# A change to a kernel

A Trainium2 kernel in raw Bass. Each change is traced through the code before it is run; then its result is given, and at the end why.

## The inputs

From the reference program:

~~~python
D_MODEL = 1024
BATCH = 1
SEQ = 256
DEPTH = 1
MEM_LEN = 256
EPS = 1e-6
S5_WIDTH = 512
S5_GROUP = 16
S5_GROUPS = S5_WIDTH // S5_GROUP
S5_STATE = 64
SGU_WIDTH = 1024
SGU_HEADS = 8
SGU_HEAD_DIM = SGU_WIDTH // SGU_HEADS
CHUNK = 128
XATTN_HEADS = 4
XATTN_HEAD_DIM = D_MODEL // XATTN_HEADS
D_FF = ((8 * D_MODEL // 3 + 255) // 256) * 256
OFF_U = S5_WIDTH
OFF_V = OFF_U + SGU_WIDTH
OFF_GA = OFF_V + SGU_WIDTH
OFF_GB = OFF_GA + D_MODEL
IN_COLS = OFF_GB + D_MODEL
DEPTH_2 = 2
GRID_W = 64
CTX_LEN = 256
HEAD_DIM = 64
BRANCH_WIDTH = D_MODEL // 2
FOURIER_GROUP_DIM = 64
FOURIER_GROUPS = BRANCH_WIDTH // FOURIER_GROUP_DIM
CONV_WIDTH = BRANCH_WIDTH
CONV_KERNEL = 31
GQA_Q_HEADS = BRANCH_WIDTH // HEAD_DIM
GQA_GROUP = 4
GQA_KV_HEADS = GQA_Q_HEADS // GQA_GROUP
DIFF_QK_DIM = HEAD_DIM
DIFF_V_DIM = 2 * HEAD_DIM
DIFF_HEADS = BRANCH_WIDTH // DIFF_V_DIM
N_BRANCH = 4
FFN_HIDDEN = -(-8 * D_MODEL // (3 * 256)) * 256
ROPE_BASE = 10000.0
Q_BLOCK = 128
LN_EPS = 1e-5
def setup_inputs(seed=0):
    out = dict(first_inputs(seed))
    for name, value in second_inputs(seed + 1).items():
        if name != "x":
            out[name + "_2"] = value
    return out
def setup_inputs(seed=0):
    import zlib
    import numpy as np
    out = dict(_drawn_inputs(seed))
    spreads = {}
    factors = {'mix_norm_g': 4.762,
     's5_lam_re': 8.0,
     's5_lam_im': 3.506,
     's5_log_step': 3.547,
     's5_b_re': 4.925,
     's5_b_im': 4.935,
     's5_c_re': 4.946,
     's5_c_im': 4.872,
     'sgu_ln_g': 8.0,
     'sgu_ln_b': 8.0,
     'sgu_bias': 7.574,
     'xattn_norm_g': 8.0,
     'mem_norm_g': 8.0,
     'ffn_norm_g': 3.892,
     'norm_mix_2': 8.0,
     'conv_b_2': 8.0,
     'conv_ln_g_2': 8.0,
     'conv_ln_b_2': 8.0,
     'q_norm_2': 8.0,
     'k_norm_2': 8.0,
     'lam_q1_2': 4.222,
     'lam_k1_2': 3.076,
     'lam_q2_2': 3.802,
     'lam_k2_2': 5.47,
     'diff_norm_2': 8.0,
     'norm_ffn_2': 6.851,
     'final_norm_2': 2.904}
    for name, (base, spread) in spreads.items():
        noise = np.random.default_rng([zlib.crc32(name.encode()), seed]).standard_normal(out[name].shape)
        drawn = base * np.exp(spread * noise) if base else spread * noise
        out[name] = __import__('jax').numpy.asarray(drawn.astype(out[name].dtype))
    for name, factor in factors.items():
        out[name] = (out[name] * factor).astype(out[name].dtype)
    return out
~~~

## The kernel

This version passes the check below. Parts that the changes do not touch are left out, as marked.

~~~python
from contextlib import ExitStack
import concourse.bass as bass
from concourse import mybir
import numpy as np
F32 = mybir.dt.float32
F32R = mybir.dt.float32r
ALU = mybir.AluOpType
ACT = mybir.ActivationFunctionType
AX = mybir.AxisListType
P = 128
T = 256
D = 1024
DC = D // P
# ... lines 14 to 16 left out
FC = F // P
# ... lines 18 to 21 left out
MEM_HEADS = 4
# ... lines 23 to 36 left out
    at = 0
# ... lines 38 to 58 left out
BANKS = {"proj0": ((0, 1), (2, 3)), "gate1": ((0,), (1,), (2,), (0,)), "proj1": ((1, 2), (0, 1)),
# ... lines 60 to 66 left out
    at, uses = 0, [0] * 4
# ... lines 68 to 83 left out
def early_order():
    fill = [("zu", 0), ("zu", 1)] + [(name, k) for name in ("mem_k", "mem_v", "zv") for k in range(4)] + [("zu", 2), ("zu", 3)]
# ... lines 86 to 91 left out
    return start, scan, fill[-1:]
# ... lines 93 to 95 left out
DENSE_AT = {x: i for i, x in enumerate([x for x in EARLY if x[0] != "ada"])}
# ... lines 97 to 106 left out
    def __init__(self, first, turn=0):
        self.first, self.turn = first, turn
# ... lines 109 to 114 left out
def build(nc, t, out, consts):
    ctx = ExitStack()
    with ctx:
        def sb(name, shape, dt=F32):
            return ctx.enter_context(nc.sbuf_tensor(name, shape, dt))
        def sem(name):
            return ctx.enter_context(nc.semaphore(name))
        raw = sb("raw", [P, RAW, UNIT])
        over = ExitStack()
        with over:
            s5h = over.enter_context(nc.sbuf_tensor("s5h", [P, 8192], F32))
        w_high = sb("w_high", [P, RAW, UNIT], F32R)
        over = ExitStack()
        with over:
            s5z = over.enter_context(nc.sbuf_tensor("s5z", [P, 4096], F32))
        w_rest = sb("w_rest", [P, REST, UNIT], F32R)
        ahead_of_n = sb("ahead_of_n", [P, 48])
        over = ExitStack()
        with over:
            n_mem = over.enter_context(nc.sbuf_tensor("n_mem", [P, DC, T], F32))
            n_x = over.enter_context(nc.sbuf_tensor("n_x", [P, DC, T], F32))
        n_high = sb("n_high", [P, DC, T], F32R)
        n_rest = sb("n_rest", [P, DC, T], F32R)
        behind_n = sb("behind_n", [P, 208])
        over = ExitStack()
        with over:
            hx = over.enter_context(nc.sbuf_tensor("hx", [P, DC, T], F32))
            hc = over.enter_context(nc.sbuf_tensor("hc", [P, DC, T], F32))
# ... lines 143 to 149 stand in the diff
        over = ExitStack()
        with over:
            ada_rows = over.enter_context(nc.sbuf_tensor("ada_rows", [P, LAYERS, P], F32))
        qd_r = sb("qd_r", [P, T], F32R)
        b_ada = sb("b_ada", [P, LAYERS, 48])
        swap = sb("swap", [P, P])
        dup = sb("dup", [P, 2, P])
        pair_ones = sb("pair_ones", [P, P])
        ones = sb("ones", [P, P])
        masks = sb("masks", [P, 4])
        cols = sb("cols", [P, NVEC])
        cols2 = sb("cols2", [P, 6])
        tapc = sb("tapc", [P, LAYERS, TAPS * HC])
        mod = sb("mod", [P, LAYERS, 96])
        modg = sb("modg", [P, LAYERS, 2, 2, DC])
        silu_c = sb("silu_c", [P, DC, 2])
        flat = sb("flat", [P, 2])
        lam = sb("lam", [P, LAYERS, 8])
        stats = sb("stats", [P, 2, 8])
        soft = sb("soft", [P, 4, 4])
        rstd = sb("rstd", [P, T])
        m = sb("m", [P, DC, T])
        gate = sb("gate", [P, DC, T])
        over = ExitStack()
        with over:
            hid_high = over.enter_context(nc.sbuf_tensor("hid_high", [P, FC, T], F32R))
            hid_rest = over.enter_context(nc.sbuf_tensor("hid_rest", [P, FC, T], F32R))
        over = ExitStack()
        with over:
            b_high = over.enter_context(nc.sbuf_tensor("b_high", [P, HC, T], F32R))
            again = ExitStack()
            with again:
                b_sq = again.enter_context(nc.sbuf_tensor("b_sq", [P, HC, T], F32))
            b_rest = over.enter_context(nc.sbuf_tensor("b_rest", [P, HC, T], F32R))
            again = ExitStack()
            with again:
                work = again.enter_context(nc.sbuf_tensor("work", [P, 9216], F32))
            work_r = over.enter_context(nc.sbuf_tensor("work_r", [P, 9216], F32R))
        over = ExitStack()
        with over:
            b_land = over.enter_context(nc.sbuf_tensor("b_land", [P, 2048], F32))
        over = ExitStack()
        with over:
            s5w = over.enter_context(nc.sbuf_tensor("s5w", [P, 11264], F32))
# ... lines 194 to 202 left out
        zu = work[:, 0:2048].rearrange("p (c t) -> p c t", c=DC)
        zv = work[:, 2048:4096].rearrange("p (a n) -> p a n", a=2)
        o_mem = work[:, 2048:4096].rearrange("p (c t) -> p c t", c=DC)
# ... lines 206 to 209 left out
        sgu_b = kv[:, 4096:5120].rearrange("p (h t) -> p h t", h=SGU_HEADS)
# ... lines 211 to 213 left out
        ln_gb = n_mem[:, :, :].rearrange("p a t -> p (a t)").rearrange("p (a n) -> p a n", a=2)
        par = n_mem[:, :, :].rearrange("p a t -> p (a t)")
        mem_kT = kv[:, 0:2048].rearrange("p (c t) -> p c t", c=DC)
        mem_v = kv[:, 2048:4096].rearrange("p (a n) -> p a n", a=2)
        kdup = kv[:, 0:1024].rearrange("p (h t) -> p h t", h=2)
# ... lines 219 to 229 stand in the diff
        def store_of(key):
            at = STORE[kind_of(key)]
            exps = [work[:, at["exp"] + i * at["step"]:at["exp"] + (i + 1) * at["step"]] for i in range(3)]
            n = 2 * at["step"]
            return exps, [work_r[:, at[x]:at[x] + n].rearrange("p (c q) -> p c q", q=T) for x in ("turned", "turned_rest")]
# ... lines 235 to 239 left out
        yb_high, yb_rest = hid_high[:, 0:DC, :], work_r[:, 2048:4096].rearrange("p (c t) -> p c t", c=DC)
# ... lines 241 to 247 left out
        s5c = kv[:, 5120:5280].rearrange("p (i n) -> p i n", i=5)
        doubled = kv[:, 4096:4608].rearrange("p (i k h n) -> p i k h n", i=2, k=4, h=2)
        squared = kv[:, 4608:4672].rearrange("p (i n) -> p i n", i=2)
# ... lines 251 to 258 left out
        L = ctx.enter_context(nc.psum_tensor("L", [P, 4, 512], F32))
        M = ctx.enter_context(nc.psum_tensor("M", [P, 4, 512], F32))
# ... lines 261 to 264 left out
        high_ready, rest_ready, unit_done = sem("high_ready"), sem("rest_ready"), sem("unit_done")
# ... lines 266 to 276 left out
        bank_free = [sem(f"bank_free{i}") for i in range(4)]
# ... lines 278 to 280 left out
        turned, turned_out = sem("turned"), sem("turned_out")
# ... lines 282 to 296 left out
        probs_T_rest, op_high, op_rest = sem("probs_T_rest"), sem("op_high"), sem("op_rest")
# ... lines 298 to 366 left out
        def after(name, b):
            return BANK_AFTER[name][b]
        def evacuated(eng, name):
            for b in range(4):
                eng.wait_ge(bank_free[b], after(name, b))
        def multiplied(eng, name):
            eng.wait_ge(unit_done, FIRST[name] + COUNT[name])
        FILL = {"mem": (), "diff": (("gate1", 0, 4), ("proj1", 0, 1)),
                "gqa": (("proj1", 1, 2), ("gate3", 0, 4), ("proj3", 0, 2), ("gate2", 0, 2))}
        AHEAD = {"mem": 0, "diff": 0, "gqa": 4}
        def fill_units(key):
            return [(key[:2] + name, k) for name, k0, k1 in FILL[kind_of(key)] for k in range(k0, k1)]
        def quarters_at(key, i):
            units, ahead, n = fill_units(key), AHEAD[kind_of(key)], len(TASKS[key])
            spread = 4 * len(units) - ahead
            at = range(ahead) if i < 0 else range(ahead + spread * i // n, ahead + spread * (i + 1) // n)
# ... lines 383 to 385 left out
        TASKS = {}
        def _tasks():
            g = group = head = 0
            for key, heads, maps in [("mem", MEM_HEADS, 1)] + [(p + k, h, n) for p in ("c0", "x0", "x1")
                                                              for k, h, n in (("diff", DIFF_HEADS, 2), ("gqa", 8, 1))]:
                tasks = []
                for h in range(heads):
                    for qt in range(2):
                        for mp in range(maps):
                            tasks.append(dict(g=g, group=group, head=head, h=h, qt=qt, map=mp,
                                              whole=mp == maps - 1, end=mp == maps - 1 and qt == 1))
# ... lines 397 to 407 left out
        def keys_of(key):
            return (0, T) if key == "mem" else (T, T) if key[0] == "c" else (0, 2 * T)
        def operand(key, what, h):
            k0, nk = keys_of(key)
            kc = slice(k0 // P, (k0 + nk) // P)
            if key == "mem":
                return {"k": mem_kT[:, 2 * h:2 * h + 2, :], "q": zu[:, 2 * h:2 * h + 2, :],
                        "v": mem_v[:, :, 2 * h * P:2 * (h + 1) * P]}[what]
            if kind_of(key) == "gqa":
                return {"k": kdup[:, h // 4, k0:k0 + nk], "q": qk[:, h // 2, :],
                        "v": vrow[:, kc, h // 4 * HEAD:(h // 4 + 1) * HEAD]}[what]
            return {"k": kdT[:, h, k0:k0 + nk], "q": dq[:, h, :], "v": vdrow[:, kc, h * P:(h + 1) * P]}[what]
        def shaped(buf, like):
            if len(like.shape) == 2:
                return buf[:, 0:like.shape[1]]
            return buf[:, 0:like.shape[1] * like.shape[2]].rearrange("p (a n) -> p a n", a=like.shape[1])
        Q_AT = {"mem": (0, 512), "gqa": (3200, 256), "diff": (4480, 256)}
        def split_of(key, what, h):
# ... lines 426 to 432 stand in the diff
                return shaped(buf[:, at + slot * w:at + (slot + 1) * w], like), shaped(work_r[:, q0 + n * qw:q0 + (n + 1) * qw], like)
            return [shaped(buf[:, at + (2 * slot + i) * w:at + (2 * slot + i + 1) * w], like) for i in range(2)]
        SPLITS, NEED = {}, {}
        def _splits():
            done = 0
            for key, tasks in TASKS.items():
                firsts = {x["h"]: i for i, x in reversed(list(enumerate(tasks)))}
# ... lines 440 to 455 stand in the diff
            l, g = grp // 3, grp % 3
            flat_rope = rope[:, :, :].rearrange("p a t -> p (a t)")
            for q in range(4):
                for s in range(2):
                    at = s * 48 + g * 16 + q * 4
# ... lines 461 to 464 left out
        def _(sp):
# ... lines 466 to 477 left out
            sp.dma_start(gate[:, :, :].rearrange("p a t -> p (a t)").rearrange("p (a n) -> p a n", a=2),
                         t["mem"][0].rearrange("(a p) n -> p a n", p=P)).then_inc(mem_in, 16)
            w_in = t["w_in"][0]
            early_from = {"xa": (w_in, 0), "zu": (w_in, HALF), "zv": (w_in, HALF + D),
# ... lines 482 to 520 left out
            def load(u, src, dst=None):
# ... lines 522 to 526 left out
                sp.dma_start(raw[:, slot, :] if dst is None else dst, src).then_inc(landed[slot], 16)
# ... lines 528 to 560 left out
            for p, l in (("c0", 0), ("x0", 0), ("c1", 1), ("x1", 1)):
# ... lines 562 to 574 left out
                other = (hx if p == "c0" else hc)[:, :, :].rearrange("p a t -> p (a t)")
                if p != "x1":
                    sp.wait_ge(h_ready, 7 if p == "c0" else 9)
                    sp.dma_start(spill, other).then_inc(spilled, 16)
# ... lines 579 to 582 left out
                if p != "x1":
                    sp.wait_ge(o_ready, NHEADS[p + "gqa"])
                    sp.wait_ge(spilled, 16 * (FULL_OF[p] + 1))
                    sp.dma_start(other, spill).then_inc(restored, 16)
                load_ffn(p + "ffn_", t["w_ffn1_2"][l], t["w_ffn3_2"][l], t["w_ffn2_2"][l])
        @block.gpsimd
        def _(pool):
# ... lines 590 to 642 left out
            for key in TASKS:
# ... lines 644 to 646 left out
                for at in range(-1, len(TASKS[key])):
                    for what, h, _, done in SPLITS[key, at]:
                        src = operand(key, what, h)
                        high, rest = split_of(key, what, h)
                        pool.wait_ge(op_high, done)
                        nc.gpsimd.tensor_tensor(rest, src, high.bitcast(F32), ALU.subtract).then_inc(op_rest, 1)
        @block.tensor
        def _(pe):
            mm = nc.tensor.matmul
            def begin(u, banks):
                pe.wait_ge(rest_ready, u.count(1))
                for b, n in banks:
                    if not isinstance(n, int) or n > 0:
                        pe.wait_ge(bank_free[b], n)
# ... lines 661 to 678 left out
            def normed_chunk(k):
                return lambda c: pe.wait_ge(n_ready, NREADY[k] + c + 1)
# ... lines 681 to 716 left out
            def cols_linear(name, before={}, chunk=None, start=0, xh=n_high, xr=n_rest):
                def one(u, j, k):
                    if isinstance(j, int) and j in before:
                        before[j]()
                    if chunk is not None and u.first == FIRST[name]:
                        first_unit(u, k, name, chunk, xh, xr)
                    else:
                        cols_unit(u, k, name, xh, xr)
                each_unit(pe, name, one, start)
            def rows_linear(name, before={}):
                def one(u, j, k):
                    if j in before:
                        before[j]()
# ... lines 730 to 738 left out
            def acc_unit(u, xh, xr, at, first, last, halfway=None):
                wh, wr = parts(u, 2)
                for c in range(2):
                    for o in range(DC):
                        if halfway is not None and c == 0 and o == DC // 2:
# ... lines 744 to 749 left out
            def acc_linear(name, xh, xr, before={}):
                first, n = FIRST[name], COUNT[name]
                if 0 in before:
                    before[0]()
                begin(Unit(first), [(b, BANK_USES[name][b]) for b in range(2)])
                def other_banks():
                    for b in range(2, 4):
                        pe.wait_ge(bank_free[b], BANK_USES[name][b])
                acc_unit(Unit(first), xh, xr, 0, True, n == 1, other_banks)
                for k in range(1, n):
                    if k in before:
                        before[k]()
                    begin(Unit(first + k), [])
                    acc_unit(Unit(first + k), xh, xr, 2 * k, False, k == n - 1)
            def turn_tokens(rows_ap, done):
                for b in range(4):
# ... lines 766 to 769 left out
                    ins.then_inc(done, 1)
            rows2 = gate[:, :, :].rearrange("p a t -> p (a t)").rearrange("p (a n) -> p a n", a=2)
            def keep_busy(n):
                for _ in range(n):
                    mm(M[:, 1, 0:T], ones[:, :], dft64[:, :], start=True, stop=True)
            def norm(k, spare=0):
                for c in range(DC):
                    pe.wait_ge(sq_ready, 4 * k + c // 2 + 1)
# ... lines 778 to 784 stand in the diff
                def score(x):
                    if x["g"] >= 2:
                        pe.wait_ge(expd, x["g"] - 1)
                    pe.wait_ge(op_rest, max(NEED[key, "k", x["h"]], NEED[key, "q", x["h"]]))
                    pairs = parts_of(x["h"], x["map"], x["qt"])
                    (kh, kr), (qh, qr) = (split_of(key, what, x["h"]) for what in "kq")
                    for i, (q, kk) in enumerate(pairs):
                        ins = product(score_bank[x["g"] % 2][:, 0:nk], qh[q], qr[q], kh[kk], kr[kk], i == 0, i == len(pairs) - 1)
                    ins.then_inc(scores, 1)
                def score_maps(x, y):
                    if x["g"] >= 2:
                        pe.wait_ge(expd, x["g"])
                    pe.wait_ge(op_rest, max(NEED[key, "k", x["h"]], NEED[key, "q", x["h"]]))
                    (kh, kr), (qh, qr) = (split_of(key, what, x["h"]) for what in "kq")
                    for i, (qq, kk) in enumerate(((qh, kh), (qr, kh), (qh, kr))):
                        for z in (x, y):
                            (q, k), = parts_of(z["h"], z["map"], z["qt"])
# ... lines 802 to 804 left out
                def turn(i, x):
# ... lines 806 to 808 left out
                    if i < 4:
                        pe.wait_ge(bank_free[3], after(before, 3))
# ... lines 811 to 814 left out
                def values(x):
                    pe.wait_ge(probs_T_rest, x["group"] + 1)
                    pe.wait_ge(op_rest, NEED[key, "v", x["h"]])
                    if x["head"]:
                        pe.wait_ge(o_ready, x["head"])
                    if x["h"] in clear:
                        clear[x["h"]]()
                    vh, vr = split_of(key, "v", x["h"])
                    for dst, sl in values_of(x["h"], head_bank):
                        for c in range(nk // P):
                            ins = product(dst, vh[:, c, sl], vr[:, c, sl], th[:, c, :], tr[:, c, :], c == 0, c == nk // P - 1)
                    ins.then_inc(attended, 1)
# ... lines 827 to 833 stand in the diff
                    score(tasks[1])
                for i, x in enumerate(tasks):
                    if i + 2 < len(tasks) and not maps:
                        score(tasks[i + 2])
                    for name, k, q in quarters_at(key, i):
                        quarter_unit(name, k, q)
                    if i + 2 < len(tasks) and maps and i % 2:
                        score_maps(tasks[i + 1], tasks[i + 2])
                    if between is not None:
                        between(i)
# ... lines 844 to 850 left out
            def token_sums(k, bank):
                for c in range(DC):
                    pe.wait_ge(sq_ready, 4 * k + c // 2 + 1)
                    ins = mm(L[:, bank, 0:T], ones[:, :], m[:, c, :], start=c == 0, stop=c == DC - 1)
# ... lines 855 to 861 left out
            def early_cols(x, acts, chunk=None):
                w, bank = early_begin(x)
                if chunk is None:
                    for o in range(2):
                        for c in range(DC):
                            ins = mm(bank[:, o * T:(o + 1) * T], w[:, c, o * P:(o + 1) * P], acts[:, c, :], start=c == 0, stop=c == DC - 1)
                else:
                    for c in range(DC):
                        chunk(c)
                        for o in range(2):
                            ins = mm(bank[:, o * T:(o + 1) * T], w[:, c, o * P:(o + 1) * P], acts[:, c, :],
                                     start=c == 0 and o == 0, stop=c == DC - 1, skip_group_check=True)
                ins.then_inc(early_done, 1)
            def early_rows(x, acts):
                w, bank = early_begin(x)
                for a in range(2):
                    for c in range(DC):
                        ins = mm(bank[:, a * T:(a + 1) * T], acts[:, c, a * P:(a + 1) * P], w[:, c, :], start=c == 0, stop=c == DC - 1)
# ... lines 880 to 892 left out
            def late_modulation(kc, slot, dst, done):
# ... lines 894 to 896 left out
                ins.then_inc(done, 1)
# ... lines 898 to 1025 left out
            cols_linear("gate_a", before=mid_hooks("gate_a"))
            pe.wait_ge(branch_ready, 2)
            acc_linear("proj_a", b_high, b_rest, before=mid_hooks("proj_a"))
            cols_linear("gate_b", before=mid_hooks("gate_b"))
            cols_linear("proj_b", before=mid_hooks("proj_b"), chunk=split_chunk(0), xh=yb_high, xr=yb_rest)
# ... lines 1031 to 1045 stand in the diff
                    pe.wait_ge(late_rows_in, 16 * 8 * 3)
                nc.tensor.transpose(M[:, bank, 0:96], ada_rows[0:96, l, :], ident[0:96, 0:96]).then_inc(mod_turned, 1)
            cols_linear("mem_o", before={1: lambda: turn_modulation(0, 2), 2: lambda: pe.wait_ge(ada_row, ADA_GROUPS)}, chunk=split_chunk(2))
            pe.wait_ge(mod_ready, 1)
            rows_m = m[:, :, :].rearrange("p a t -> p (a t)").rearrange("p (a n) -> p a n", a=2)
            def feed_forward(pre):
                k, next_ = FFN_NORM[pre], NEXT_NORM.get(pre)
                norm(k, 10)
                cols_linear(pre + "ffn_up", chunk=normed_chunk(k))
                if pre == "":
                    pe.wait_ge(ctx_in, 16)
                    turn_tokens(rows_m, turned)
                all_hid = FC // 2 * (HID_OF[pre] + 1)
                before = {0: lambda: pe.wait_ge(hid_ready, all_hid - 1), FC // 2 - 1: lambda: pe.wait_ge(hid_ready, all_hid)}
                if next_:
                    before[6] = lambda: norm(next_)
                acc_linear(pre + "ffn_down", hid_high, hid_rest, before=before)
            feed_forward("")
            for num, (p, l, s) in enumerate(PASSES):
# ... lines 1065 to 1068 left out
                first_chunk = normed_chunk(NORM_OF[p])
                def fourier_heads():
                    evacuated(pe, p + "four")
# ... lines 1072 to 1086 left out
                def turn_v():
                    evacuated(pe, p + "kv")
# ... lines 1089 to 1149 left out
                def head_read(k):
                    pe.wait_ge(o_ready, NHEADS[p + "diff"] - DIFF_HEADS + k)
# ... lines 1152 to 1185 left out
            for b in range(4):
# ... lines 1187 to 1191 left out
                ins.then_inc(turned, 1)
        @block.scalar
        def _(act):
            A = nc.scalar.activation
            def linear(name, one, beside={}, start=0):
                def step(u, j, k):
                    ahead_high(act, u, UNITS)
                    if one is not None:
                        act.wait_ge(unit_done, u.count(1))
                        ins = one(j, k, u)
                        if ins is not None:
                            ins.then_inc(bank_free[k % 4], 1)
                    if isinstance(j, int) and j in beside:
                        beside[j]()
                each_unit(act, name, step, start)
            def out_to(name, dst, func=ACT.Copy, scale=1.0, beside={}, start=0):
                linear(name, lambda j, k, u: A(dst[:, 2 * j:2 * j + 2, :].rearrange("p a t -> p (a t)"), L[:, k % 4, :], func,
                                               scale=scale), beside, start)
# ... lines 1210 to 1212 left out
            def squares_of(k, h):
# ... lines 1214 to 1217 left out
                for b in range(4):
                    if k in BEFORE_NORM:
                        act.wait_ge(bank_free[b], after(BEFORE_NORM[k], b))
# ... lines 1221 to 1230 left out
            def norm(k, h, shift, split=True):
                squares_of(k, h)
                root_of(k)
                if split:
                    highs_of(k, shift)
            def split_high_of(src, sem_, base, scale=1.0, b0=0, b1=4, dst=n_high):
                for b in range(b0, b1):
                    act.wait_ge(sem_, base + b + 1)
                    A(dst[:, 2 * b:2 * b + 2, :], src[:, 2 * b:2 * b + 2, :], ACT.Copy, scale=scale).then_inc(n_high_ready, 1)
            def gate_out(name, k):
# ... lines 1241 to 1243 left out
                bank = BANKS[name[2:]][k][0] if at else k
                A(gate[:, 2 * k:2 * k + 2, :].rearrange("p a t -> p (a t)"), L[:, bank, :], ACT.Tanh,
                  scale=0.5).then_inc(bank_free[bank], 1)
            def unit_ended(name, k, more=True):
                if name[2:6] == "gate":
# ... lines 1249 to 1260 stand in the diff
                            act.wait_ge(attended, x["head"])
                        src = operand(key, what, h)
                        A(split_of(key, what, h)[0], src, ACT.Copy).then_inc(op_high, 1)
                def exponentials(i, x):
                    act.wait_ge(neg_max, x["g"] + 1)
                    if i >= 3:
                        act.wait_ge(probs_T, tasks[i - 3]["group"] + 1)
                    A(exps[i % 3][:, 0:nk], score_bank[x["g"] % 2][:, 0:nk], ACT.Exp, bias=soft[:, x["g"] % 4, 0:1],
                      accum_out=soft[:, x["g"] % 4, 2:3]).then_inc(expd, 1)
                def turned_high(x):
                    act.wait_ge(probs_T, x["group"] + 1)
                    if x["qt"] == 0 and x["head"]:
# ... lines 1273 to 1280 stand in the diff
                    split(i)
                    if i + 1 < len(tasks):
                        exponentials(i + 1, tasks[i + 1])
                    if i and tasks[i - 1]["whole"]:
                        turned_high(tasks[i - 1])
                    for name, k in ended_at(key, i - 1):
                        unit_ended(name, k)
                    if i in beside:
                        beside[i]()
                turned_high(tasks[-1])
                for name, k in ended_at(key, len(tasks) - 1):
                    unit_ended(name, k)
# ... lines 1293 to 1312 left out
            A(rows[:, 9, :], rows[:, 7, :], ACT.Sin, scale=0.5).then_inc(s5_act, 1)
            A(rows[:, 10, :], rows[:, 3, :], ACT.Tanh, scale=0.5).then_inc(s5_act, 1)
# ... lines 1315 to 1322 left out
            for i in range(2):
                for g in range(2):
                    A(cblk[:, i, :, g, :], craw[:, i, :, :], ACT.Copy, scale=masks[:, 2 * i + g:2 * i + g + 1]).then_inc(s5_cblk, 1)
# ... lines 1326 to 1339 left out
            def early(x):
# ... lines 1341 to 1348 left out
                bank = L[:, DENSE_AT[x] % 2, :]
                if name == "zv":
                    A(zv[:, 0, k * T:(k + 1) * T], bank[:, 0:T], ACT.Gelu_apprx_tanh, accum_out=soft[:, 0, k:k + 1])
                    A(zv[:, 1, k * T:(k + 1) * T], bank[:, T:2 * T], ACT.Gelu_apprx_tanh, accum_out=soft[:, 1, k:k + 1]).then_inc(early_out, 1)
# ... lines 1353 to 1358 left out
                A(dst, src, ACT.Gelu_apprx_tanh if name == "zu" else ACT.Copy).then_inc(early_out, 1)
# ... lines 1360 to 1379 left out
            for b in range(8):
# ... lines 1381 to 1389 left out
                if b == 5:
# ... lines 1391 to 1393 left out
                    act.dma_start(kv[:, 4096:5120], t["sgu_bias"].rearrange("o h t -> o (h t)").partition_broadcast(P)).then_inc(sgu_in, 16)
# ... lines 1395 to 1414 left out
            def glu_out(j, k, u):
                for b in range(2):
                    A(ln_square[:, 512 * b:512 * (b + 1)], L[:, b, :], ACT.Sigmoid).then_inc(bank_free[b], 1)
# ... lines 1418 to 1420 left out
            out_to("gate_a", gate, ACT.Sigmoid)
            linear("proj_a", None)
            act.wait_ge(merged, 4)
            out_to("gate_b", gate, ACT.Sigmoid, beside={1: lambda: split_high_of(zu, sgu_out, 0, dst=yb_high)})
            def merged_high(b):
                multiplied(act, "gate_b")
                split_high_of(m, merged, 4, b0=b, b1=b + 1)
            linear("proj_b", None, {b + 1: (lambda b=b: merged_high(b)) for b in range(3)})
            merged_high(3)
            linear("out", None)
# ... lines 1431 to 1439 stand in the diff
            ada_out(5, L[:, 2, :])
            linear("mem_o", None)
            def feed_forward(pre, h, shift):
                norm(FFN_NORM[pre], h, shift)
                if pre == "":
# ... lines 1445 to 1447 left out
                def one(j, k2, u):
# ... lines 1449 to 1451 left out
                    buf = (k2 // 2) % 2
# ... lines 1453 to 1457 left out
                    A(gate[:, 4 * buf:4 * buf + 2, :].rearrange("p a t -> p (a t)"), L[:, k2 % 4, :], ACT.Silu).then_inc(up_act, 1)
                    return None
                first, n = FIRST[pre + "ffn_up"], COUNT[pre + "ffn_up"]
                def step(u, j, k2):
# ... lines 1462 to 1465 left out
                for j in range(4):
                    step(Unit(first + j), j, j)
# ... lines 1468 to 1475 left out
                for j in range(n // 4 * 4, n):
                    step(Unit(first + j), j, j % 4)
                k = NEXT_NORM.get(pre)
                if k is None:
# ... lines 1480 to 1487 left out
            for num, (p, l, s) in enumerate(PASSES):
# ... lines 1489 to 1493 left out
                def doubled_out(num, bank):
                    at = T * PASSES[num][2]
                    act.wait_ge(kd_dup, 2 * num + 2)
                    A(kdup[:, :, at:at + T], M[:, bank, :].rearrange("p (h t) -> p h t", h=2), ACT.Copy).then_inc(kd_dupc, 1)
# ... lines 1498 to 1559 left out
                def head_square(c):
                    act.wait_ge(o_ready, NHEADS[p + "diff"] - 3 + c)
# ... lines 1562 to 1583 left out
                act.wait_ge(o_ready, NHEADS[p + "gqa"])
# ... lines 1585 to 1601 left out
        def _(dve):
# ... lines 1603 to 1608 left out
            def linear(name, one=None, beside={}, start=0, until={}):
                def step(u, j, k):
                    ahead_rest(dve, u, UNITS)
                    if isinstance(j, int) and j in until:
                        until[j]()
                    if one is not None:
                        dve.wait_ge(unit_done, u.count(1))
                        one(j, k, u)
                    if isinstance(j, int) and j in beside:
                        beside[j]()
                each_unit(dve, name, step, start)
            def mean_of(k):
                dve.wait_ge(sum_ready, k + 1)
                V.tensor_scalar(rstd[:, :], M[:, 0, 0:T], 1.0 / D, EPS, ALU.mult, ALU.add).then_inc(ms_ready, 1)
# ... lines 1623 to 1651 left out
            def turn_out(h, base):
                for b in range(4):
                    dve.wait_ge(turned, base + b + 1)
# ... lines 1655 to 1659 left out
            def n_split(src, count, scale=None, b0=0, b1=4, to_high=n_high, to_rest=n_rest):
                for b in range(b0, b1):
                    dve.wait_ge(n_high_ready, count + b + 1)
                    rest, x, high = to_rest[:, 2 * b:2 * b + 2, :], src[:, 2 * b:2 * b + 2, :], to_high[:, 2 * b:2 * b + 2, :].bitcast(F32)
                    if scale is None:
                        V.tensor_tensor(rest, x, high, ALU.subtract).then_inc(m_split, 1)
                    else:
                        V.scalar_tensor_tensor(rest, x, scale, high, ALU.mult, ALU.subtract).then_inc(m_split, 1)
            def merge_unit(name, k):
# ... lines 1669 to 1671 left out
                for x, (bank, used) in enumerate(UNIT_USES[name, k]):
# ... lines 1673 to 1678 left out
                    dve.wait_ge(bank_free[gate_bank], gate_used + 1)
                    V.scalar_tensor_tensor(g if at else mm_, g, 1.0, L[:, bank, :], ALU.add, ALU.mult).then_inc(bank_free[bank], 1)
                    dve.wait_ge(bank_free[bank], used + 1)
# ... lines 1682 to 1690 left out
            def add_to_h(name, h, gain, beside={}):
                def one(j, k, u):
# ... lines 1693 to 1695 left out
                    ins.then_inc(bank_free[k % 4], 1)
                linear(name, one, beside)
                evacuated(dve, name)
                dve.sem_inc(h_ready, 1)
            def merge_rows(name, first, beside={}):
# ... lines 1701 to 1704 left out
                for b in range(5):
                    if b < 4:
                        V.tensor_tensor(pair(m if first else gate, b), pair(gate, b), L[:, b, :], ALU.mult).then_inc(bank_free[b], 1)
                    if b:
                        dve.wait_ge(bank_free[b - 1], after(name, b - 1))
                        if first:
# ... lines 1711 to 1717 stand in the diff
                def negative_max(x):
                    dve.wait_ge(scores, x["g"] + 1)
                    V.tensor_reduce(soft[:, x["g"] % 4, 0:1], score_bank[x["g"] % 2][:, 0:nk], AX.X, ALU.max,
                                    negate=True).then_inc(neg_max, 1)
                def normalise(i, x):
# ... lines 1723 to 1726 left out
                    if negl is None:
                        V.tensor_scalar(e, e, soft[:, s, 3:4], None, ALU.mult).then_inc(probs, 1)
                    elif x["map"] == 0:
                        link(V.tensor_scalar(e, e, soft[:, s, 3:4], None, ALU.mult))
                    else:
                        first = exps[(i - 1) % 3][:, 0:nk]
                        link(V.tensor_scalar(soft[:, s, 1:2], soft[:, s, 3:4], negl, None, ALU.mult))
                        V.scalar_tensor_tensor(first, e, soft[:, s, 1:2], first, ALU.mult, ALU.add).then_inc(probs, 1)
                def turned_rest(x):
                    dve.wait_ge(probs_T_high, x["group"] + 1)
                    at = slice(x["qt"] * P, (x["qt"] + 1) * P)
                    V.tensor_tensor(tr[:, 0:nk // P, at], turned_bank[x["group"] % 2][:, 0:nk].rearrange("p (c q) -> p c q", q=P),
                                    th[:, 0:nk // P, at].bitcast(F32), ALU.subtract).then_inc(probs_T_rest, 1)
# ... lines 1740 to 1747 stand in the diff
                        head_out(tasks[i - 2])
                    if i and tasks[i - 1]["whole"]:
                        turned_rest(tasks[i - 1])
                    if kind_of(key) == "diff":
                        for y in tasks[i + 1:i + 3] if i % 2 else ():
                            negative_max(y)
                    elif i + 2 < len(tasks):
                        negative_max(tasks[i + 2])
                    if i == 0 and kind_of(key) == "diff":
# ... lines 1757 to 1761 left out
                turned_rest(tasks[-1])
# ... lines 1763 to 1766 left out
            def step(ins):
# ... lines 1768 to 1781 left out
            C3 = float(2 * np.pi - C1 - C2)
# ... lines 1783 to 1798 left out
            def token_mean(k, bank):
                dve.wait_ge(sum_ready, k + 1)
                V.tensor_scalar(rstd[:, :], L[:, bank, 0:T], 1.0 / D, EPS, ALU.mult, ALU.add).then_inc(ms_ready, 1)
# ... lines 1802 to 1879 left out
            for b in range(8):
# ... lines 1881 to 1894 left out
                if b == 7:
                    dve.wait_ge(early_out, DENSE_AT["zv", 3] + 1)
                    link(V.tensor_reduce(stats[:, :, 0:1], soft[:, 0:2, :], AX.X, ALU.add))
                    V.tensor_scalar(stats[:, :, 1:2], stats[:, :, 0:1], -1.0 / D, None, ALU.mult).then_inc(ln_sum, 1)
# ... lines 1899 to 1916 left out
            V.tensor_scalar(stats[:, :, 3], stats[:, :, 2], 1.0 / D, EPS, ALU.mult, ALU.add).then_inc(ln_sum, 1)
# ... lines 1918 to 1938 left out
            evacuated(dve, "glu")
# ... lines 1940 to 1942 left out
            def gated():
                for b in range(4):
                    dve.wait_ge(sgu_mm, b + 1)
                    x = zu[:, 2 * b:2 * b + 2, :].rearrange("p a t -> p (a t)")
# ... lines 1947 to 1952 left out
            evacuated(dve, "gate_a")
            merge_rows("proj_a", True)
            def modulation_out(l, bank):
                dve.wait_ge(mod_turned, l + 1)
                for s in range(2):
                    link(V.tensor_tensor(mod[:, l, s * 48:(s + 1) * 48], M[:, bank, s * 48:(s + 1) * 48], b_ada[:, l, :], ALU.add))
# ... lines 1959 to 1965 left out
            linear("gate_b", beside={2: lambda: n_split(zu, NHIGH_EVENTS["yb"], to_high=yb_high, to_rest=yb_rest)})
            def proj_b_out(j, k, u):
                g, mm_ = (x[:, 2 * j:2 * j + 2, :].rearrange("p a t -> p (a t)") for x in (gate, m))
                if j == 0:
                    evacuated(dve, "gate_b")
                V.tensor_tensor(g, g, L[:, k, :], ALU.mult).then_inc(bank_free[k], 1)
                dve.wait_ge(bank_free[k], after("proj_b", k))
                V.tensor_tensor(mm_, mm_, g, ALU.add).then_inc(merged, 1)
                if j:
                    n_split(m[:, :, :], NHIGH_EVENTS["merged"], b0=j - 1, b1=j)
            linear("proj_b", proj_b_out)
            n_split(m[:, :, :], NHIGH_EVENTS["merged"], b0=3)
            one = lambda c: flat[:, 1:2]
# ... lines 1979 to 1986 stand in the diff
                norm(FFN_NORM[pre], h, gain, shift)
                first, cnt = FIRST[pre + "ffn_up"], COUNT[pre + "ffn_up"]
                base = FC // 2 * HID_OF[pre]
                steps = n[0]
                def pair(i, k2, gates, done):
# ... lines 1992 to 2000 left out
                    dve.wait_ge(dve_step, done + 1)
                    dve.sem_inc(bank_free[k2 - 1], 1)
                    dve.sem_inc(bank_free[k2], 1)
                    V.tensor_copy(hi_, hh).then_inc(dve_step, 1)
                    dve.wait_ge(dve_step, done + 2)
# ... lines 2006 to 2028 left out
                if next_ is None:
# ... lines 2030 to 2038 left out
                for b in range(4):
# ... lines 2040 to 2042 left out
                    ins.then_inc(bank_free[b], 1)
# ... lines 2044 to 2150 left out
                linear(p + "kv", beside={0: lambda: taps(9, 3)})
# ... lines 2152 to 2181 left out
                attention(p + "diff", lambda h_, bank: V.tensor_copy(oT[:, h_, :], bank[:, 0:T]), lam[:, l, 5:6],
                          {1: conv_centre, 7: conv_mean_square, 9: conv_scale, 11: conv_split, 15: lambda: head_means(0)})
# ... lines 2184 to 2201 left out
            for b in range(4):
                dve.wait_ge(turned, 4 + b + 1)
# ... lines 2204 to 2254 left out
~~~

## The check

Each version is built for the chip and then run in the instruction-level simulator with its race detector on. The run must end, and the outputs must be finite and agree with the reference within bounds. A version can fail by a data race, a semaphore race, a deadlock, NaN or inf, wrong values, a read of memory that it has not written, or a refusal by the build. The simulator fills memory that was never written with NaN and refuses most reads of bytes that still belong to an earlier tile.

## Change 1, to the kernel above

~~~diff
--- before.py
+++ after.py
@@ -143,7 +143,10 @@
         hx_r = sb("hx_r", [P, DC, T], F32R)
         hc_r = sb("hc_r", [P, DC, T], F32R)
         spill = nc.dram_tensor("spill", (P, DC * T), F32).ap()
-        kv = sb("kv", [P, 5632])
+        over = ExitStack()
+        with over:
+            kv = over.enter_context(nc.sbuf_tensor("kv", [P, 5632], F32))
+        kv_r = sb("kv_r", [P, 5632], F32R)
         ident = sb("ident", [P, P])
         dft64 = sb("dft64", [P, 2 * P])
         rope = sb("rope", [P, 2, T])
@@ -219,11 +222,11 @@
         vrow = kv[:, 1024:1536].rearrange("p (a n) -> p a n", a=4)
         kdT = kv[:, 1536:3584].rearrange("p (h t) -> p h t", h=HC)
         vdrow = kv[:, 3584:5632].rearrange("p (a n) -> p a n", a=4)
-        STORE = {"mem": dict(k=("w", 4096), v=("w", 5120), q=("w", 6144), turned=7168, turned_rest=7680, exp=8192, step=256),
+        STORE = {"mem": dict(k=("c", 0), v=("w", 4096), q=("w", 6144), turned=7168, turned_rest=7680, exp=8192, step=256),
                  "gqa": dict(k=("h", 0), v=("h", 1024), q=("h", 1536), turned_rest=1024, exp=5504, turned=7040, step=512),
                  "diff": dict(k=("h", 0), v=("w", 0), q=("q", 0), turned_rest=1024, exp=5504, turned=7040, step=512)}
         SHARE = {"mem": dict(k=1, q=1, v=1), "gqa": dict(k=4, q=2, v=4), "diff": dict(k=1, q=1, v=1)}
-        BUFFERS = {"mem": dict(k=1, q=2, v=1), "gqa": dict(k=1, q=2, v=1), "diff": dict(k=2, q=1, v=1)}
+        BUFFERS = {"mem": dict(k=MEM_HEADS, q=2, v=MEM_HEADS), "gqa": dict(k=1, q=2, v=1), "diff": dict(k=2, q=1, v=1)}
         WORDS = {"mem": dict(k=512, q=512, v=512), "gqa": dict(k=512, q=256, v=256), "diff": dict(k=512, q=256, v=512)}
         def kind_of(key):
             return key if key == "mem" else key[2:]
@@ -426,7 +429,12 @@
             kind, like = kind_of(key), operand(key, what, h)
             n, w, (home, at) = h // SHARE[kind][what], WORDS[kind][what], STORE[kind][what]
             other = hx_r if key[0] == "c" else hc_r
-            buf = {"w": work_r, "q": qd_r, "h": other[:, :, :].rearrange("p a t -> p (a t)")}[home]
+            buf = {"w": work_r, "q": qd_r, "h": other[:, :, :].rearrange("p a t -> p (a t)"),
+                   "c": hc_r[:, :, :].rearrange("p a t -> p (a t)")}[home]
+            if key == "mem" and what != "q":
+                rest = {"k": kv_r[:, 0:2048].rearrange("p (c t) -> p c t", c=DC)[:, 2 * h:2 * h + 2, :],
+                        "v": kv_r[:, 2048:4096].rearrange("p (a n) -> p a n", a=2)[:, :, 2 * h * P:2 * (h + 1) * P]}[what]
+                return shaped(buf[:, at + h * w:at + (h + 1) * w], like), rest
             slot = n % BUFFERS[kind][what]
             if what == "q":
                 q0, qw = Q_AT[kind]
@@ -440,16 +448,18 @@
                 kind = kind_of(key)
                 for at in range(-1, len(tasks)):
                     events = []
-                    for what in "kqv":
+                    operands = [(what, h) for what in "kqv" for h in range(0, len(firsts), SHARE[kind][what])]
+                    if kind == "mem":
+                        operands.sort(key=lambda x: x[1])
+                    for what, h in operands:
                         share, held = SHARE[kind][what], BUFFERS[kind][what]
-                        for h in range(0, len(firsts), share):
-                            free = h - (held - 1) * share
-                            when = firsts[free] + (1 if what == "v" else -2) if free > 0 else -1
-                            if when == at:
-                                done += 1
-                                events.append((what, h, tasks[firsts[max(free, 0)]], done))
-                                for i in range(share):
-                                    NEED[key, what, h + i] = done
+                        free = h - (held - 1) * share
+                        when = firsts[free] + (1 if what == "v" else -2) if free > 0 else -1
+                        if when == at:
+                            done += 1
+                            events.append((what, h, tasks[firsts[max(free, 0)]], done))
+                            for i in range(share):
+                                NEED[key, what, h + i] = done
                     SPLITS[key, at] = events
         _splits()
         def rows_to_columns(eng, grp, landed_):
@@ -778,7 +788,7 @@
                     ins = mm(M[:, 0, 0:T], ones[:, :], m[:, c, :], start=c == 0, stop=c == DC - 1)
                 ins.then_inc(sum_ready, 1)
                 keep_busy(spare)
-            def attention(key, before, parts_of, values_of, beside={}, clear={}, between=None):
+            def attention(key, before, parts_of, values_of, beside={}, clear={}, between=None, ahead=None):
                 tasks = TASKS[key]
                 nk = keys_of(key)[1]
                 exps, (th, tr) = store_of(key)
@@ -827,7 +837,9 @@
                 for name, k, q in quarters_at(key, -1):
                     quarter_unit(name, k, q)
                 maps = kind_of(key) == "diff"
-                if maps:
+                if ahead is not None:
+                    ahead(lambda: (score(tasks[0]), score(tasks[1])))
+                elif maps:
                     score_maps(tasks[0], tasks[1])
                 else:
                     score(tasks[0])
@@ -1031,15 +1043,15 @@
             cols_linear("out", before=mid_hooks("out"), chunk=split_chunk(1))
             norm(2, 6)
             mid("norm", 2)
-            cols_linear("mem_q", chunk=normed_chunk(2))
-            evacuated(pe, "mem_q")
             def fill(i):
                 pe.wait_ge(fill_in[i % 2], 16 * (i // 2 + 1))
+                if i == 0:
+                    evacuated(pe, "mem_q")
                 late_modulation(i, fill_slot[i % 2], L[:, 2, :], fill_done)
             attention("mem", "mem_q",
                       lambda h, mp, qt: [((slice(None), c, slice(qt * P, (qt + 1) * P)), (slice(None), c)) for c in range(2)],
                       lambda h, bank: [(bank[:, d * T:(d + 1) * T], slice(d * P, (d + 1) * P)) for d in range(2)],
-                      between=fill)
+                      between=fill, ahead=lambda scores_: cols_linear("mem_q", before={3: scores_}, chunk=normed_chunk(2)))
             def turn_modulation(l, bank):
                 pe.wait_ge(ada_rows_in, 16 * 8 * 3)
                 if l:
@@ -1249,12 +1261,14 @@
                     gate_out(name, k)
                 if more:
                     ahead_high(act, Unit(FIRST[name] + k + 1), UNITS)
-            def attention(key, beside={}):
+            def attention(key, beside={}, ahead=None):
                 nk = keys_of(key)[1]
                 exps, (th, tr) = store_of(key)
                 tasks = TASKS[key]
-                def split(at):
+                def split(at, only=None):
                     for what, h, x, _ in SPLITS[key, at]:
+                        if only is not None and h != only:
+                            continue
                         if what != "v" and x["g"]:
                             act.wait_ge(scores, x["g"])
                         if what == "v" and x["head"]:
@@ -1273,8 +1287,11 @@
                         act.wait_ge(attended, x["head"])
                     A(th[:, 0:nk // P, x["qt"] * P:(x["qt"] + 1) * P],
                       turned_bank[x["group"] % 2][:, 0:nk].rearrange("p (c q) -> p c q", q=P), ACT.Copy).then_inc(probs_T_high, 1)
-                split(-1)
-                exponentials(0, tasks[0])
+                if ahead is None:
+                    split(-1)
+                    exponentials(0, tasks[0])
+                else:
+                    ahead(lambda h: split(-1, h), lambda: exponentials(0, tasks[0]))
                 if kind_of(key) == "diff":
                     ahead_high(act, Unit(FIRST[fill_units(key)[0][0]]), UNITS)
                 for i, x in enumerate(tasks):
@@ -1431,9 +1448,10 @@
             norm(2, hx, lambda c: flat[:, 0:1])
             act.wait_ge(mid_done, 8)
             ada_out(4, M[:, 2, :])
-            out_to("mem_q", zu, scale=float(D // MEM_HEADS) ** -0.5)
-            evacuated(act, "mem_q")
-            attention("mem")
+            def mem_q_out(split, first):
+                out_to("mem_q", zu, scale=float(D // MEM_HEADS) ** -0.5,
+                       beside={0: lambda: split(0), 1: lambda: split(1), 2: lambda: (split(2), first()), 3: lambda: split(3)})
+            attention("mem", ahead=mem_q_out)
             multiplied(act, "mem_q")
             split_high_of(o_mem, o_ready, 0)
             act.wait_ge(fill_done, 8)
@@ -1711,7 +1729,7 @@
                             dve.sem_inc(merged, 1)
                         else:
                             V.tensor_tensor(pair(m, b - 1), pair(m, b - 1), pair(gate, b - 1), ALU.add).then_inc(merged, 1)
-            def attention(key, out_of, negl=None, beside={}):
+            def attention(key, out_of, negl=None, beside={}, ahead=None):
                 nk = keys_of(key)[1]
                 exps, (th, tr) = store_of(key)
                 tasks = TASKS[key]
@@ -1740,8 +1758,11 @@
                 def head_out(x):
                     dve.wait_ge(attended, x["head"] + 1)
                     out_of(x["h"], head_bank).then_inc(o_ready, 1)
-                negative_max(tasks[0])
-                negative_max(tasks[1])
+                if ahead is None:
+                    negative_max(tasks[0])
+                    negative_max(tasks[1])
+                else:
+                    ahead(lambda: (negative_max(tasks[0]), negative_max(tasks[1])))
                 for i, x in enumerate(tasks):
                     normalise(i, x)
                     if (key, i - 2) in END_OF:
@@ -1979,8 +2000,8 @@
             zero = lambda c: flat[:, 0:1]
             add_to_h("out", hx, one)
             norm(2, hx, lambda c: col("xattn_norm_g", c), zero)
-            linear("mem_q")
-            attention("mem", lambda h, bank: V.tensor_copy(o_mem[:, 2 * h:2 * h + 2, :].rearrange("p a t -> p (a t)"), bank))
+            attention("mem", lambda h, bank: V.tensor_copy(o_mem[:, 2 * h:2 * h + 2, :].rearrange("p a t -> p (a t)"), bank),
+                      ahead=lambda first: linear("mem_q", beside={2: first}))
             n_split(o_mem, NHIGH_EVENTS["o_mem"])
             add_to_h("mem_o", hx, one, {1: lambda: modulation_out(0, 2)})
             def feed_forward(pre, h, gain, shift, out_gain):
~~~

### Trace

1. Hunks in order.
   - `kv` becomes an overlay and `kv_r` (F32R, 5632 words) takes the same bytes.
   - `STORE`/`BUFFERS` for "mem": k high goes to `hc_r` word 0, v high to `work_r` 4096, with four slots each. q keeps two slots at 6144.
   - `split_of` puts the k and v rests in `kv_r`.
   - `_splits` sorts the mem events by head.
   - PE: mem_q runs inside attention, with scores 0 and 1 before unit 3. `evacuated(pe, "mem_q")` moves into `fill(0)`.
   - ACT: splits run beside the mem_q units, the first exponential beside unit 2, and `evacuated(act, "mem_q")` disappears.
   - DVE: the first two `negative_max` calls run beside unit 2.

2. Space. `kv_r` follows the exit of its `over` block, in the same form as `w_high` after `s5h`. Both tensors have 5632 four-byte words, so it takes the same bytes with no net growth. v high covers 4096 + h*512, which is 4096..6144. q high covers 6144..7168, and `turned` begins at 7168. k high covers `hc_r` 0..2048, exactly DC*T. No slots overlap.

3. Operand shapes and in-place rests. For head h, k is `mem_kT[:, 2h:2h+2, :]` and its rest is the same slice through `kv_r`. v at h=3 is columns 768..1024 of both rows, again identical. Pool computes `src - high` elementwise onto its own source. It first waits `op_high >= done`, so ACT's read of that source has completed. The q rest at `Q_AT` 0 + h*512 lies likewise on `zu`. Pool accesses SBUF only, so the operands are legal.

4. Event numbering. k has four buffers, so `free = h-3 <= 0` and all four go at -1; v does the same. q0 and q1 go at -1. q2 has free 1, `firsts[1]` = 2, when 0. q3 has free 2, `firsts[2]` = 4, when 2. Sorted, the -1 list is k0 q0 v0 k1 q1 v1 k2 v2 k3 v3 = 1..10, then q2 = 11 and q3 = 12. ACT calls `split(-1, 0)` to `split(-1, 3)`, which is the same order as Pool's loop, so `op_high` and `op_rest` counts agree.

5. Could the moved waits form a cycle? PE does units 0, 1, 2 and then scores 0 and 1. Both scores are head 0 and need `op_rest >= 2`. That needs ACT's k0 and q0 after unit 0 and Pool's subtracts. DVE prepares unit 2 through `ahead_rest`, then waits for the two scores. ACT after unit 2 does k2 and v2, then waits `neg_max >= 1`. None of these needs unit 3. PE then takes unit 3. The printed lines show no cycle; the bodies of `ahead_high` and `ahead_rest` are left out.

6. PSUM on PE. `fill` writes L bank 2, and before its first write it now waits `evacuated(pe, "mem_q")`. `turn` keeps the bank_free[3] wait for i < 4. `score_bank` and `head_bank` are defined in lines left out, so their distance from the mem_q banks is undecided. The norm's use of M bank 0 is read by `mean_of` before n_ready and so before unit 0.

7. Former readers of the new stores. The uses of `hc_r` and of `work` 4608..5120 and 5632..6144 before mem_q sit partly in left-out lines. `hc` is filled from context only after `pe.wait_ge(ctx_in, 16)` in `feed_forward("")`. No conflict is printed.

8. The removed ACT wait. Before the change, ACT wrote all of `zu`, waited in `evacuated(act, "mem_q")` for the four `bank_free` counts, and only then split q. Those counts are attached to ACT's own writes: `ins.then_inc(bank_free[k % 4], 1)`. Does anything replace that wait?

9. Unit 0 on ACT, j = 0, k = 0:
   - `ahead_high`;
   - wait `unit_done`;
   - A writes `zu[:, 0:2, :]` (work words 0..512) from L bank 0 and increments bank_free[0];
   - `beside[0]` calls `split(0)`.
   
   The split loop yields (k, 0), (q, 0), (v, 0) with x = tasks[0]. `if what != "v" and x["g"]` is false because g is 0, and the v test on `x["head"]` is false for head 0. So no wait is issued. The k0 copy reads `kv`; the q0 copy then reads `zu[:, 0:2, :]`, the words written two instructions earlier. No semaphore stands between write and read.

10. Unit 1: A writes `zu[:, 2:4, :]`, words 512..1024. `split(1)` issues k1, q1, v1. For q1 free = 0, so x is again tasks[0] and no wait is issued. ACT does wait `unit_done` for unit 1, but PE's unit 1 begins on bank 1 and in the printed code does not depend on ACT's write of bank 0. That wait therefore does not order unit 0's write either, and it comes after q0 was read. For q2 at i = 0, the printed route through `neg_max` was passed for head 0 scores, which do not depend on unit 2's write.

11. Does queue order suffice? ACT's queue is strict FIFO, but that gives issue order. The Trainium skill's VectorE page reports that a same-engine read after write without a semaphore can be stale, names the ScalarE accumulator case too, and says AWS's compiler treats such an edge as needing a semaphore. The page also says one intervening DVE op removed the stale read in its measurement, and k0 is such an intervening op on ACT. That is an observed timing on another engine, not a completion edge. The kernel's own style agrees: `dve.wait_ge(bank_free[k], after("proj_b", k))` follows DVE's own write of `g` before DVE rereads it.

12. Does a later wait rescue it? Pool's read waits on `op_high`, which the q0 copy raises; this comes after the unordered read. `evacuated(pe, ...)` is on another queue. The q0 and q1 reads stay unordered on every schedule.

13. Weighing. Aliases, numbering and the interleaving of queues hold as far as printed. The fault met first is ACT's copy of `zu[:, 0:2, :]` right after unit 0, whose ordering went with `evacuated(act, "mem_q")`. The forecast is a data race reported on `zu`/`work`. The remaining doubt is whether the detector grants ACT completion order, along with the unseen bank definitions.

Verdict before the run: it fails with a data race (chance of passing: 20 in 100).

### Result

The version failed with a data race.

~~~text
RaceCondition: Single-core race (core 0)
READ(work) without proper synchronization with prior op WRITE(work) which is Activation instruction #187, but this READ is only synchronized with Activation instructions through #185.
Prior Instruction I-16172 : ACT Activation wait:S[unit_done]>=20 out=[dt.float32@work_set:[[9216, 128], [1, 512]]] in=[dt.float32@L_set:[[2048, 128], [1, 512]], 0, 0.0625, 0] func=ActivationFunctionType.Copy  update:S[bank_free0]++1
Current Instruction I-16174 : ACT Activation out=[dt.float32r@work_r_set+6144:[[9216, 128], [1, 512]]] in=[dt.float32@work_set:[[9216, 128], [1, 512]], 0, 1, 0] func=ActivationFunctionType.Copy  update:S[op_high]++1
~~~

## Trying a fix

Step 9 found it. I-16172, #187, is the unit 0 write of `zu` raising `bank_free0`; I-16174 is the q0 copy at `work_r_set+6144`, synchronized only through #185. A wait on each unit's own `bank_free[h]` before `split(h)` covers q1, q2 and q3 too and keeps the overlap.

~~~diff
--- before.py
+++ after.py
@@ -1450,6 +1450,11 @@
             ada_out(4, M[:, 2, :])
             def mem_q_out(split, first):
+                def read_back(h):
+                    act.wait_ge(bank_free[h], after("mem_q", h))
+                    split(h)
+                    if h == 2:
+                        first()
                 out_to("mem_q", zu, scale=float(D // MEM_HEADS) ** -0.5,
-                       beside={0: lambda: split(0), 1: lambda: split(1), 2: lambda: (split(2), first()), 3: lambda: split(3)})
+                       beside={h: (lambda h=h: read_back(h)) for h in range(4)})
             attention("mem", ahead=mem_q_out)
             multiplied(act, "mem_q")
~~~

Each wait follows the ACT write whose increment it counts, so it adds no cycle. By unit 3 all four counts have been waited for, as in the removed `evacuated(act, "mem_q")`, which also covers the later q2 and q3 copies. No count or space changes. The risk is a second fault hidden by this one: earlier users of the `hc_r` bytes, the score banks, or the Pool waits in left-out lines. Chance of passing: 76 in 100.

The patched version passed the check.

The run confirms that a wait on each unit's own `bank_free[h]` suffices under this check; it was not run on a chip. The patch cures the fault and keeps the splits beside mem_q. It holds back slightly more than the race needs: the k and v copies do not read `zu`, so the wait could stand just before each q copy. The forecast's risks in left-out lines did not show.

## Why change 1 failed

The deciding rule, from the message and in line with the VectorE page of the Trainium skill, is that queue order on one engine does not make a read after write safe: the read must be ordered after the writer's completion, by a wait from which that completion follows or by an explicit drain. Before the change, `evacuated(act, "mem_q")` supplied it between `out_to` and `attention("mem")`.

Harm on a chip is unclear: that page measured stale reads for adjacent instructions and says one intervening DVE op removed them. Here the k0 copy intervenes, on ScalarE.

The trace in hindsight. The forecast was right, and for the real cause. Steps 8 and 9 decided it, and step 10 rightly extended it to q1.

Step 7 counts "`work` 4608..5120 and 5632..6144" among "the new stores". With k at 4096, v at 5120 and rests at `2 * slot + 1`, the passing kernel already kept the k and v rests there, though it wrote them only after mem_q. The step also leaves out 4096..4608 and 5120..5632: they held the k and v highs, and now hold v0 and v2, whose copies are issued beside the mem_q units, so their earlier uses mattered as well.

Steps 5, 6 and 7 rested in part on left-out lines: the bodies of `ahead_high` and `ahead_rest`, the bank definitions, and the earlier uses. The message settles step 13's doubt about the detector: it does not take ACT's queue order as completion order. The patched version shows no fault of those kinds under this check.

To carry over. When a block of copies is moved from after a whole linear stage to beside each unit, check that each copy reading a unit's output on the same engine is still ordered after that output's completion, by its own wait, through a chain of other waits or by an explicit drain, since the `evacuated` call at the stage's end that had supplied this order may be gone.
